# A change to a kernel

A Trainium2 kernel in raw Bass. Each change is traced through the code before it is run; then its result is given, and at the end why.

## The inputs

From the reference program:

~~~python
D_MODEL = 1024
BATCH = 1
SEQ = 256
DEPTH = 2
GRID_W = 64
CTX_LEN = 256
HEAD_DIM = 64
Q_BLOCK = 128
D_FF = 2816
N_MOD = 9
ROPE_BASE = 10000.0
EPS = 1e-6
NEG = -1e30
A_HEADS = 8
A_KV_HEADS = 2
A_WINDOW = 128
B_HEADS = 4
B_V_DIM = 2 * HEAD_DIM
C_HEADS = 8
C_Q_RANK = 768
C_KV_RANK = 256
C_NOPE = 64
C_ROPE = 32
C_V = 64
D_HEADS = 8
D_WIN_ROWS = 8
D_WIN_COLS = 16
N_EVEN = (DEPTH + 1) // 2
N_ODD = DEPTH // 2
AB_SPLITS = (A_HEADS * HEAD_DIM, B_HEADS * 2 * HEAD_DIM, A_KV_HEADS * HEAD_DIM, A_KV_HEADS * HEAD_DIM, B_HEADS * 2 * HEAD_DIM, B_HEADS * B_V_DIM)
AB_Q_WIDTH = AB_SPLITS[0] + AB_SPLITS[1]
AB_IN = sum(AB_SPLITS)
AB_OUT = A_HEADS * HEAD_DIM + B_HEADS * B_V_DIM
CD_SPLITS = (C_Q_RANK, D_HEADS * HEAD_DIM, C_KV_RANK + C_ROPE, D_HEADS * HEAD_DIM, D_HEADS * HEAD_DIM)
CD_Q_WIDTH = CD_SPLITS[0] + CD_SPLITS[1]
CD_IN = sum(CD_SPLITS)
CD_OUT = C_HEADS * C_V + D_HEADS * HEAD_DIM
NORM_EPS = 1e-6
D_FF_2 = 2752
A_HEADS_2 = 6
A_WIDTH = 384
def setup_inputs(seed=0):
    out = dict(first_inputs(seed))
    for name, value in second_inputs(seed + 1).items():
        if name != "x":
            out[name + "_2"] = value
    return out
def setup_inputs(seed=0):
    import zlib
    import numpy as np
    out = dict(_drawn_inputs(seed))
    spreads = {}
    factors = {'a_q_norm': 8.0,
     'a_k_norm': 8.0,
     'a_sink': 8.0,
     'b_q_norm': 4.565,
     'b_k_norm': 4.424,
     'b_lambda_q1': 6.615,
     'b_lambda_k1': 8.0,
     'b_lambda_q2': 5.075,
     'b_lambda_k2': 7.941,
     'c_q_a_norm': 8.0,
     'c_kv_a_norm': 5.801,
     'c_q_nope_norm': 8.0,
     'c_q_rope_norm': 8.0,
     'c_k_nope_norm': 8.0,
     'c_k_rope_norm': 8.0,
     'd_q_norm': 8.0,
     'd_k_norm': 8.0,
     'd_rpb': 3.79,
     'ffn1_norm_2': 2.958,
     'rwkv_k_k_2': 7.21,
     'rwkv_k_a_2': 4.365,
     'rwkv_ln_w_2': 5.464,
     'rwkv_ln_b_2': 8.0,
     'rwkv_vres_mu_2': 11.185,
     'rwkv_v0_2': 16.687,
     'dsa_kv_norm_2': 6.484,
     'ffn2_norm_2': 4.386,
     'final_norm_2': 7.886}
    for name, (base, spread) in spreads.items():
        noise = np.random.default_rng([zlib.crc32(name.encode()), seed]).standard_normal(out[name].shape)
        drawn = base * np.exp(spread * noise) if base else spread * noise
        out[name] = jnp.asarray(drawn.astype(out[name].dtype))
    for name, factor in factors.items():
        out[name] = (out[name] * factor).astype(out[name].dtype)
    return out
~~~

## The kernel

This version passes the check below. Parts that the changes do not touch are left out, as marked.

~~~python
from contextlib import ExitStack, contextmanager
import numpy as np
import concourse.bass as bass
from concourse import mybir
F32 = mybir.dt.float32
ALU = mybir.AluOpType
ACT = mybir.ActivationFunctionType
AX = mybir.AxisListType
P = 128
D = 1024
KD = D // P
T = 256
TC = 512
CH = 256
CHUNK = KD * CH
WEIGHT_SLOTS = 4
N_MOD = 9
# ... lines 18 to 23 stand in the diff
NEG = -1e30
# ... lines 25 to 34 left out
LORA, MV = 9, 25
# ... lines 36 to 38 left out
def param_layout():
# ... lines 40 to 48 left out
    for n, w in widths:
# ... lines 50 to 55 stand in the diff
SHARED2 = [("cosr", T), ("sinr", T), ("retm", 4 * 384), ("prodm", 512), ("levelm", LEVELS * 128), ("scanm", 768),
           ("causal", 2 * T)]
class Hand:
    def __init__(self, eng, plan):
        self.eng, self.plan = eng, plan
        self.wait_ge = eng.wait_ge
        self.seen, self.per = {}, {}
        self.turn, self.stages, self.per_turn = None, 0, {}
        self.job = {"A": 0, "V": 0, "chunk": 0, "split": 0}
    def next(self, sem, n=1):
        self.seen[sem] = self.seen.get(sem, 0) + n
        return self.seen[sem] if self.turn is None or not self.per.get(sem) else self.turn * self.per[sem] + self.seen[sem]
    @contextmanager
    def repeat(self, turns, jobs, per=None):
        per = per or {}
        before = dict(self.seen)
        with self.eng.Fori(0, turns) as i:
            self.turn, self.per, self.per_turn = i, per, jobs
            yield i
        for sem, n in self.seen.items():
            assert n - before.get(sem, 0) == per.get(sem, 0), (sem, n - before.get(sem, 0))
        self.turn = None
        for sem, n in per.items():
            self.seen[sem] += n * (turns - 1)
        for kind, n in jobs.items():
            self.job[kind] += n * (turns - 1)
    def take(self, pool):
        self.job[pool] += 1
        return self.job[pool] - 1
    def _turns(self, value, kind="A"):
        return value if self.turn is None else self.turn * (self.per_turn[kind] // 4) + value
    def opens(self, job):
        return self._turns(job // 4 + 1)
    def fills(self, job):
        return self._turns(job // 4 + 1)
    def frees(self, job):
        return self._turns(job // 4 + 2)
    def lands(self, chunk):
        value = 16 * (chunk // WEIGHT_SLOTS + 1)
        return value if self.turn is None else self.turn * (4 * self.per_turn["chunk"]) + value
    def splits(self, chunk):
        return self._turns(chunk // WEIGHT_SLOTS + 2, "chunk")
    def uses(self, split):
        return split if self.turn is None else self.turn * self.per_turn["split"] + split
# ... lines 100 to 105 left out
def build(nc, A, stop=None):
# ... lines 107 to 109 left out
    with ctx:
        def sb(name, shape):
            return ctx.enter_context(nc.sbuf_tensor(name, shape, F32))
        def sem(name):
            return ctx.enter_context(nc.semaphore(name))
# ... lines 115 to 118 left out
        bmod = sb("bmod", [P, 2, 144])
        cT = sb("cT", [P, KD, 32])
# ... lines 121 to 132 left out
        h_lo = over("h_lo", arena_at, [P, KD, TC])
# ... lines 134 to 137 left out
        banks = {p: [ctx.enter_context(nc.psum_tensor(f"bank{p}{b}", [P, 512], F32)) for b in range(4)] for p in "AV"}
        full = {p: [sem(f"full_{p}{b}") for b in range(4)] for p in "AV"}
        freed = {p: [sem(f"freed_{p}{b}") for b in range(4)] for p in "AV"}
        landed = [sem(f"chunk_landed{s}") for s in range(WEIGHT_SLOTS)]
        used = [sem(f"chunk_used{s}") for s in range(WEIGHT_SLOTS)]
        s_par, s_x, s_tab, s_tab2 = sem("params_in"), sem("x_in"), sem("tables1_in"), sem("tables2_in")
        s_bias, s_biasroom, s_room = sem("biases_in"), sem("biases_room"), sem("tables2_room")
        s_out, s_vdone = sem("out_stored"), sem("out_ready")
        v_self, a_self, pe_self = sem("vector_step"), sem("scalar_step"), sem("tensor_step")
        v_pe, a_pe = sem("vector_made_operand"), sem("scalar_made_operand")
        v_a, a_v = sem("vector_made_for_scalar"), sem("scalar_made_for_vector")
        v_g, g_pe = sem("vector_made_for_pool"), sem("pool_made_operand")
        mod_turn = sem("modulation_turn")
        x_made, h_made = sem("x_tiles_made"), sem("h_tile_made")
        head_summed = sem("index_head_summed")
        split_used, hi_made = sem("split_used"), sem("leading_part_made")
        plan = {"writer": None}
        def par(name, i=0, n=1, rows=slice(0, P)):
            at = PK[name][0] + i
            return pk[rows, at:at + n]
        cat = {}
# ... lines 159 to 177 left out
        squares, _ = room(0, KD, TC)
        silb, _end = room(20480, 4, TC)
        hid32, _end = room(_end, 2, TC)
        rsum, _ = room(22528, TC)
        assert _end <= 24064
        cond_rows, _ = room(0, 4, CH)
        side_mods, _ = room(24064, 4 * N_MOD * 4)
        side_rows, _ = room(24064 + 4 * N_MOD * 4, 2, CH)
        def groups(n):
            return [(0, 0)] if n == T else [(0, 0), (1, T)]
        def pe_norm(pe, n):
            pe.stage()
            j = pe.take("V")
            pe.wait_ge(freed["V"][j % 4], pe.opens(j))
            bank = banks["V"][j % 4]
            stream.let_go()
            for k in range(KD):
                if k % 2 == 0:
# ... lines 196 to 214 stand in the diff
                out = silb[:, k % 4, :] if split else hT[:, k, :]
                if affine:
                    for g, o in groups(n):
                        ins = act.eng.activation(out[:, o:o + T], out[:, o:o + T], ACT.Identity,
                                                 bias=mods[:, 8 * (affine - 1) + k, g:g + 1],
                                                 scale=mods[:, 8 * affine + k, g:g + 1])
                if split:
                    if affine:
                        ins.then_inc(a_self, 1)
                        act.wait_ge(a_self, act.next(a_self))
                    act.eng.activation(h_hi[:, k, 0:n], out[:, 0:n], ACT.Copy).then_inc(a_v, 1)
                else:
                    ins.then_inc(h_made, 1)
        def act_first(act, S, i):
            c, sp = plan[S["name"]]["chunk"] + i, plan[S["name"]]["split"] + i
# ... lines 230 to 251 left out
        def pe_split(pe, S, chunk, out, cols, tokens, rows=False, first=False):
# ... lines 253 to 266 left out
        def pe_split_tile(pe, S, chunk, c, w, n, first=False):
            j = pe.take("A")
            pe.wait_ge(freed["A"][j % 4], pe.opens(j))
            pe_split(pe, S, chunk, banks["A"][j % 4][0:w, 0:n], slice(c, c + w), slice(0, n),
                     first=first).then_inc(full["A"][j % 4], 1)
        def pe_split_rows(pe, S, chunk, c, w, n):
            for tt in range(n // P):
                j = pe.take("A")
# ... lines 275 to 288 stand in the diff
        def act_root(act, job, out, over, eps):
            act.wait_ge(full["V"][job % 4], act.fills(job))
            bank = banks["V"][job % 4]
# ... lines 292 to 300 stand in the diff
            v.wait_ge(v_self, v.next(v_self))
            for k in range(KD + 2 * bool(split)):
                if k < KD:
                    out = silb[:, k % 4, 0:n] if split else hT[:, k, 0:n]
                    if affine:
                        ins = v.eng.tensor_tensor(out, xT[:, k, 0:n], rsum[:, 0:n], ALU.mult)
                    else:
                        ins = v.eng.scalar_tensor_tensor(out, xT[:, k, 0:n], par(gain, k), rsum[:, 0:n], ALU.mult, ALU.mult)
                    if affine or split:
                        ins.then_inc(v_self, 1)
                        v.wait_ge(v_self, v.next(v_self))
                        v.eng.sem_inc(v_a, 1)
                    elif gain != "final":
                        ins.then_inc(h_made, 1)
                if split and k >= 2:
                    v.wait_ge(a_v, v.next(a_v))
                    v.eng.tensor_tensor(split["h_lo"][:, k - 2, 0:n], silb[:, (k - 2) % 4, 0:n], h_hi[:, k - 2, 0:n].bitcast(F32),
                                        ALU.subtract).then_inc(h_made, 1)
            if gain == "final":
                ins.then_inc(s_vdone, 1)
        class Stream:
            def __init__(self):
                self.pending, self.held = None, None
            def next(self, pe):
                c = pe.job["chunk"]
                pe.job["chunk"] += 1
                pe.wait_ge(landed[c % WEIGHT_SLOTS], pe.lands(c))
                self.pending, self.held = self.held, c % WEIGHT_SLOTS
                return ring[:, c % WEIGHT_SLOTS, :]
            def mm(self, pe, out, lhsT, rhs, start, stop):
                ins = pe.eng.matmul(out, lhsT, rhs, start=start, stop=stop)
                if self.pending is not None:
                    ins.then_inc(used[self.pending], 1)
                    self.pending = None
                return ins
            def let_go(self):
                self.pending, self.held = self.held, None
        stream = Stream()
        def by_k(chunk, kt=KD, w=CH):
            return chunk[:, 0:kt * w].rearrange("p (k c) -> p k c", k=kt)
        def segment(cols):
            out = []
            for c in range(0, cols, CH):
                tiles = [(q, min(P, cols - c - q)) for q in range(0, min(CH, cols - c), P)]
# ... lines 345 to 352 stand in the diff
                hi, lo = w
                a, b = rhs
                pairs = ((lo, a), (hi, b), (hi, a))
                for q, (l, r) in enumerate(pairs):
                    ins = pe.eng.matmul(out, l[wc], r, start=start and q == 0, stop=stop and q == 2)
                    if first and q == 0:
                        ins.then_inc(split_used, 1)
                return ins
            def run(cols):
# ... lines 362 to 368 stand in the diff
                    if kind == "down":
                        if jobs is None:
                            jobs = []
                            for p in "AAAAVVVV":
                                j = pe.take(p)
                                pe.wait_ge(freed[p][j % 4], pe.opens(j))
                                jobs.append((p, j))
                            hidden_at = 0
                        pe.wait_ge(v_pe, pe.next(v_pe))
                    pe.wait_ge(used[c % WEIGHT_SLOTS], pe.splits(c))
                    if kind == "down":
                        w = [m[:, b, :].rearrange("p (r c) -> p r c", r=2) for m in (w_hi, w_lo)]
                        for q, (_, rows) in enumerate(tiles):
# ... lines 382 to 391 left out
                    w = [m[:, b, :].rearrange("p (k c) -> p k c", k=KD) for m in (w_hi, w_lo)]
                    p = "A" if kind == "gate" else "V"
                    for q, (col, width) in enumerate(tiles):
                        j = pe.take(p)
                        pe.wait_ge(freed[p][j % 4], pe.opens(j))
                        for k in range(KD):
                            if i == 0 and q == 0:
                                pe.wait_ge(h_made, h_tiles[k])
# ... lines 400 to 415 stand in the diff
                        for _, w in tiles:
                            j = act.take("A")
                            act.wait_ge(full["A"][j % 4], act.fills(j))
                            act.eng.activation(silb[0:w, j % 4, 0:n], banks["A"][j % 4][0:w, 0:n],
                                               ACT.Silu).then_inc(freed["A"][j % 4], 1)
                    if kind == "up":
                        for q, (_, w) in enumerate(tiles):
                            act.wait_ge(v_a, act.next(v_a))
# ... lines 424 to 446 stand in the diff
                                            ALU.mult).then_inc(freed["V"][jv % 4], 1)
                        v.wait_ge(freed["V"][jv % 4], v.frees(jv))
                        v.eng.sem_inc(v_a, 1)
                    for q, (_, w) in enumerate(tiles):
                        v.wait_ge(a_v, v.next(a_v))
                        v.eng.tensor_tensor(hid_lo[0:w, at, 0:n], hid32[0:w, q, 0:n], hid_hi[0:w, at, 0:n].bitcast(F32),
                                            ALU.subtract).then_inc(v_self, 1)
                        v.wait_ge(v_self, v.next(v_self))
# ... lines 455 to 461 stand in the diff
            for c, (p, j) in enumerate(jobs):
                v.wait_ge(full[p][j % 4], v.fills(j))
                bank = banks[p][j % 4]
                for g, o in groups(n):
                    s = 0.5 if m is None else 1.0 if m == "one" else mods[:, 8 * m + c, g:g + 1]
                    ins = v.eng.scalar_tensor_tensor(xT[:, c, o:o + T], bank[:, o:o + T], s, xT[:, c, o:o + T],
                                                     ALU.mult, ALU.add)
                ins.then_inc(freed[p][j % 4], 1)
                v.wait_ge(freed[p][j % 4], v.frees(j))
                if last and c % 2:
                    v.eng.sem_inc(x_made, 1)
        def pe_tiles(pe, chunk, kt, plan_, rhs_of, first=False):
            for q, (c, w, n) in enumerate(plan_):
                j = pe.take("A")
                pe.wait_ge(freed["A"][j % 4], pe.opens(j))
# ... lines 477 to 482 left out
        def pe_rows(pe, chunk, kt, c, w, n, lhs_of):
            for tt in range(n // P):
                j = pe.take("A")
                pe.wait_ge(freed["A"][j % 4], pe.opens(j))
# ... lines 487 to 490 left out
        def act_out(act, dst, rows=slice(0, P), width=None, func=ACT.Copy, bias=None, scale=1.0, skip=0):
# ... lines 492 to 494 left out
            src = bank[rows, skip:width]
            if len(dst.shape) == 3:
                src = src.rearrange("p (a b) -> p a b", a=dst.shape[1])
# ... lines 498 to 516 left out
                    for q in range(len(it["tiles"])):
                        ins = pe.eng.matmul(bank[:, 0:it["n"]], ones[it["size"]], sq[i % 2][:, q * it["n"]:(q + 1) * it["n"]],
                                            start=q == 0, stop=q == len(it["tiles"]) - 1)
# ... lines 520 to 522 left out
                for tile in it["tiles"]:
# ... lines 524 to 535 left out
                    rot[i - 1] = [base + q for q in range(len(items[i - 1]["tiles"]))]
                    base += len(items[i - 1]["tiles"])
            return norm, rot, base
        def act_heads(act, items, sq, rt):
            act.stage()
            norm, _, _ = heads_jobs(items, act.job["V"])
# ... lines 542 to 549 left out
                for q, tile in enumerate(items[i]["tiles"]):
# ... lines 551 to 559 left out
        def vec_heads(v, items, rt, inv_t, rot_t):
            v.stage()
            norm, rot, end = heads_jobs(items, v.job["V"])
# ... lines 563 to 570 left out
                    for q, tile in enumerate(it["tiles"]):
# ... lines 572 to 576 left out
                        elif q == len(it["tiles"]) - 1:
# ... lines 578 to 580 left out
                    for _ in it["tiles"]:
                        v.eng.sem_inc(v_pe, 1)
            def rotate(i):
                it = items[i]
                n = it["n"]
                for q, tile in enumerate(it["tiles"]):
                    v.wait_ge(full["V"][rot[i][q] % 4], v.fills(rot[i][q]))
                    bank = banks["V"][rot[i][q] % 4]
                    _, cos, sin = it["rot"]
                    v.eng.tensor_tensor(rot_t[:, 0:n], bank[:, 0:n], cat[sin][:, 0:n], ALU.mult).then_inc(freed["V"][rot[i][q] % 4], 1)
# ... lines 591 to 602 left out
        def item(tiles, n, size, over=None, gains=None, rot=None):
            return {"tiles": tiles, "n": n, "size": size, "over": over or size, "gains": gains, "rot": rot}
# ... lines 605 to 628 left out
        def pe_att(pe, gs, W, side=0):
            pe.stage()
            us = flat(gs)
            for st in att_steps(gs, side):
                u = st["front"]
                if u is not None:
                    for parts in us[u][2]["maps"]:
                        j = pe.take("V")
                        pe.wait_ge(freed["V"][j % 4], pe.opens(j))
                        bank = banks["V"][j % 4]
                        for i, (q, k) in enumerate(parts):
# ... lines 640 to 652 stand in the diff
                    j = pe.take("A")
                    pe.wait_ge(freed["A"][j % 4], pe.opens(j))
                    bank = banks["A"][j % 4]
                    pe.wait_ge(v_pe, pe.next(v_pe))
# ... lines 657 to 659 left out
                if st["group"] is not None:
                    g = st["group"]
                    pe.wait_ge(freed["A"][turned % 4], pe.frees(turned))
                    jo = pe.take("A")
                    pe.wait_ge(freed["A"][jo % 4], pe.opens(jo))
# ... lines 665 to 667 left out
                    for c, val in enumerate(gs[g]["vals"]):
                        ins = pe.eng.matmul(bank[r, 0:n], val, W["pT"][:, g % 2, c, 0:n], start=c == 0,
                                            stop=c == len(gs[g]["vals"]) - 1)
                    ins.then_inc(full["A"][jo % 4], 1)
# ... lines 672 to 684 stand in the diff
            act.stage()
            us = flat(gs)
            jobs, end = att_jobs(gs, act.job["A"], side)
            scores = act.job["V"]
            for st in att_steps(gs, side):
                u = st["front"]
                if st["rows"] is not None:
                    c, j = st["rows"], jobs["rows", st["rows"]]
                    act.job["chunk"] += 1
                    act.wait_ge(full["A"][j % 4], act.fills(j))
                    act.eng.activation(side_rows[:, c % 2, :], banks["A"][j % 4][:, 0:CH], ACT.Copy).then_inc(freed["A"][j % 4], 1)
# ... lines 696 to 733 left out
        def vec_att(v, gs, W, side=0):
            v.stage()
            us = flat(gs)
            jobs, end = att_jobs(gs, v.job["A"], side)
            v.job["chunk"] += side
            for u in range(len(us) + DEEP - 1):
# ... lines 740 to 765 left out
                if done >= 0:
# ... lines 767 to 771 left out
                    st = W["st"]
# ... lines 773 to 847 left out
        bias1, _ = room(16000, 16, T)
# ... lines 849 to 902 left out
        gate, s1 = room(s1, 3, T)
# ... lines 904 to 920 left out
        U, _ = room(s3 - 2 * 12 * P, 384)
        SA, _ = room(s3 - 2 * 12 * P + 384, 384)
        S, _ = room(s3 - 2 * 12 * P + 768, 2, 192)
# ... lines 924 to 949 left out
        def pe_mod(pe):
            pe.stage()
            stream.let_go()
            pe.wait_ge(a_pe, pe.next(a_pe))
            jm = pe.take("V")
# ... lines 955 to 961 stand in the diff
                    j = pe.take("A")
                    pe.wait_ge(freed["A"][j % 4], pe.opens(j))
                    for k in range(KD):
                        g = slice(32 * (k % 4), 32 * (k % 4) + 32)
# ... lines 966 to 969 left out
                for c, j in enumerate(jobs):
                    pe.wait_ge(freed["A"][j % 4], pe.frees(j))
                    for t in range(2):
                        ins = stream.mm(pe, banks["V"][jm % 4][:, bass.ds(i * 16 + 4 * c + 2 * t, 2)],
                                        cond_rows[:, c, t * P:(t + 1) * P], cat["sel"], True, True)
                ins.then_inc(mod_turn, 1)
# ... lines 976 to 982 stand in the diff
                    act.wait_ge(full["A"][j % 4], act.fills(j))
                    act.eng.activation(cond_rows[:, c, :], banks["A"][j % 4][:, 0:CH], ACT.Copy).then_inc(freed["A"][j % 4], 1)
# ... lines 985 to 1000 stand in the diff
            pe.stage()
            for c in range(KD):
                if c % 2 == 0:
                    w = by_k(stream.next(pe))
                p = "A" if c < 4 else "V"
                j = pe.take(p)
                pe.wait_ge(freed[p][j % 4], pe.opens(j))
# ... lines 1008 to 1033 left out
        def act_mix0(act):
            act.stage()
            items = rope_items0()
            norm, _, _ = heads_jobs(items, act.job["V"])
# ... lines 1038 to 1099 left out
        def act_mix1(act):
            act.stage()
            items = items1a()
            norm, _, _ = heads_jobs(items, act.job["V"])
# ... lines 1104 to 1117 left out
            norm, _, _ = heads_jobs(items, act.job["V"])
# ... lines 1119 to 1451 left out
        def vec_mix2(v, l):
# ... lines 1453 to 1485 left out
                E.tensor_scalar(w2[:, t, :], bank[:, 0:T], 1e-24, None, ALU.max).then_inc(freed["V"][j % 4], 1)
# ... lines 1487 to 1540 left out
                E.tensor_tensor(k_[:, t, :], bank[:, 0:T], v_[:, t, :], ALU.mult).then_inc(freed["V"][j % 4], 1)
# ... lines 1542 to 1557 left out
            for lev in range(LEVELS):
# ... lines 1559 to 1570 left out
                for m in ([Xh, XTh] if lev < LEVELS - 1 else [XTh]):
                    for q in range(3):
# ... lines 1573 to 1575 left out
                        dst = m[:, 2 * q:2 * q + 2, :]
                        E.tensor_tensor(dst, dst, bank[:, :].rearrange("p (a b) -> p a b", a=2), ALU.add).then_inc(freed["V"][j % 4], 1)
# ... lines 1578 to 1592 left out
                    E.tensor_copy(dst[o, :], bank[o, 0:384]).then_inc(freed["V"][j % 4], 1)
# ... lines 1594 to 1602 left out
                    E.tensor_tensor(S1, bank[:, 0:192], S[:, ci % 2, :], ALU.add).then_inc(freed["V"][j % 4], 1)
# ... lines 1604 to 1617 left out
                E.scalar_tensor_tensor(yr[:, t, :], bank[:, 0:T], -1.0 / 64, yr[:, t, :], ALU.mult, ALU.add).then_inc(freed["V"][j % 4], 1)
# ... lines 1619 to 1662 left out
        def _(eng):
            pe = Hand(eng, plan)
            plan["writer"] = pe
            for p in "AV":
                for b in range(4):
                    eng.sem_inc(freed[p][b], 1)
            eng.wait_ge(s_par, 16 * 4)
            pe.wait_ge(v_pe, pe.next(v_pe))
            j = pe.take("V")
            pe.wait_ge(freed["V"][j % 4], pe.opens(j))
            bank = banks["V"][j % 4]
# ... lines 1674 to 1686 stand in the diff
                pe_norm(pe, TC)
                pe_mix0(pe)
            ffn("f0b", TC, F1)
            ffn("f1a", TC, F1)
# ... lines 1691 to 1705 left out
        def _(eng):
            act = Hand(eng, plan)
            for dst, src in ((pk, "pack"), (const, "const"), (bmod, "bmod"), (cT, "cT")):
                eng.dma_start(dst[:], A[src]).then_inc(s_par, 16)
            eng.dma_start(xT[:], A["xT"]).then_inc(s_x, 16)
            eng.dma_start(shared[:, 0:sum(w for _, w in SHARED)], A["tab1"]).then_inc(s_tab, 16)
            eng.wait_ge(s_par, 16 * 4)
            act.wait_ge(v_a, act.next(v_a))
            eng.activation(small[:, 5:7], small[:, 5:7], ACT.Exp).then_inc(a_v, 1)
            eng.activation(cT[:], cT[:], ACT.Silu).then_inc(a_self, 1)
            act.wait_ge(a_self, act.next(a_self))
# ... lines 1717 to 1728 stand in the diff
                act.stage()
            ffn("f0b", TC, F1, 7)
            ffn("f1a", TC, F1, 1)
# ... lines 1732 to 1746 left out
        def _(eng):
# ... lines 1748 to 1751 left out
            v.eng.tensor_tensor(small[:, 3:4], lam[:, 2:3], lam[:, 3:4], ALU.mult).then_inc(v_pe, 1)
            eng.tensor_scalar(small[:, 4:5], par("sub"), 1.0 - LAM_INIT, None, ALU.mult)
            j = v.take("V")
            v.wait_ge(full["V"][j % 4], v.fills(j))
            bank = banks["V"][j % 4]
            eng.tensor_copy(small[:, 5:7], bank[:, 0:2]).then_inc(freed["V"][j % 4], 1)
            v.wait_ge(freed["V"][j % 4], v.frees(j))
            eng.sem_inc(v_a, 1)
            v.wait_ge(a_v, v.next(a_v))
            eng.tensor_tensor(small[:, 7:8], small[:, 5:6], small[:, 6:7], ALU.subtract).then_inc(v_self, 1)
            v.wait_ge(v_self, v.next(v_self))
# ... lines 1763 to 1783 stand in the diff
                eng.sem_inc(s_biasroom, 1)
                vec_mix1(v)
                eng.sem_inc(s_room, 1)
            ffn("f1b", T, F1, 7, None, 8)
            if on("g0a"):
                eng.wait_ge(s_tab2, 16)
            for l in range(2):
# ... lines 1791 to 1794 left out
                ffn(f"g{l}b", T, F2, None, f"n2_{l}", None)
            if on("end"):
                vec_norm(v, T, None, "final")
        @block.gpsimd
        def _(eng):
            g = Hand(eng, plan)
            if on("mix0"):
                pool_rest(g, SPLIT0, 9)
            if on("mix1"):
                eng.wait_ge(s_biasroom, 1)
                eng.dma_start(bias1, A["bias"]).then_inc(s_bias, 16)
# ... lines 1806 to 1808 left out
            for l in range(2):
                if on(f"mix{2 + l}"):
                    pool_rest(g, SPLIT2[l], 14)
                    first = plan[f"mix{2 + l}"] + 30 + (12 if l else 9) + 6
                    g.wait_ge(v_g, g.next(v_g))
                    for lev in range(LEVELS):
                        if lev:
                            g.wait_ge(full["A"][(first + 3 * lev - 1) % 4], g.fills(first + 3 * lev - 1))
# ... lines 1817 to 1821 left out
        def _(eng):
# ... lines 1823 to 1847 left out
def _columns(chunks, w, width=CH):
    kt = w.shape[0] // P
    for c in range(0, w.shape[1], width):
        part = w[:, c:c + width]
        out = np.zeros((P, kt, width), np.float32)
        out[:, :, :part.shape[1]] = part.reshape(kt, P, -1).transpose(1, 0, 2)
        flat = np.zeros((P, CHUNK), np.float32)
        flat[:, :kt * width] = out.reshape(P, -1)
        chunks.append(flat)
def _rows(chunks, w):
    for r in range(0, w.shape[0], CH):
        out = np.zeros((2, P, D), np.float32)
# ... lines 1860 to 1870 stand in the diff
    heads = np.arange(512).reshape(8, 64)
# ... lines 1872 to 1878 stand in the diff
            pairs = np.concatenate([np.concatenate([heads[h], heads[h + 4]]) for h in range(4)])
            _columns(ch, np.concatenate([aq[:, pairs], bq, ak, bk, av, bv], axis=1))
            _columns(ch, I["w_mod"][1])
            _columns(ch, I["ab_w_out"][0])
# ... lines 1883 to 1922 left out
    for n, value in (("one", 1.0), ("eps", EPS), ("gn_eps", GN_EPS)):
# ... lines 1924 to 1962 left out
def _tables():
# ... lines 1964 to 1966 left out
    first = np.concatenate([am, *_axial(16), *_axial(8)], axis=1).astype(f32)
# ... lines 1968 to 1995 left out
def layout(inputs):
    I = {n: np.asarray(a) for n, a in inputs.items()}
    first, second = _tables()
# ... lines 1999 to 2010 left out
    A = {n: nc.dram_tensor(f"in_{n}", a.shape, F32, kind="ExternalInput").ap() for n, a in arrays.items()}
# ... lines 2012 to 2016 left out
~~~

## The check

Each version is built for the chip and then run in the instruction-level simulator with its race detector on. The run must end, and the outputs must be finite and agree with the reference within bounds. A version can fail by a data race, a semaphore race, a deadlock, NaN or inf, wrong values, a read of memory that it has not written, or a refusal by the build. The simulator fills memory that was never written with NaN and refuses most reads of bytes that still belong to an earlier tile. The race detector takes semaphore waits and drains, with what follows from them, as order. Queue order serves between TensorE's matmuls and transposes, except in the row-tile case below; on another engine it does not order a compute instruction's write after an earlier compute instruction's read, whatever the distance. It also counts as data races, when nothing orders them, two engines on one PSUM bank and 32-partition quadrant, reads included; two matmuls from different row tiles of one tiling mode into one bank and quadrant; and two Pool instructions in which different Q7 cores both read or both write the same 16 partitions, the cores being counted from each operand's start partition. A wait on an engine's compute instruction covers its earlier compute instructions. Most reads of SBUF or PSUM bytes last written under another tensor's name are refused, padding included.

## Change 1, to the kernel above

~~~diff
--- before.py
+++ after.py
@@ -18,6 +18,9 @@
 F1, F2 = 2816, 2752
 SEG = 1024
 SEG_TURNS = 2
+BESIDE = 8
+MOD_FIRST = 3
+MOD_CH = D // CH
 FR = mybir.dt.float32r
 EPS = 1e-6
 GN_EPS = 64e-5
@@ -50,6 +53,9 @@
         out[n] = (at, w)
         at += w
     return out, at
+def beside(cols):
+    n = 2 * -(-cols // CH)
+    return [1 + (0 < q <= BESIDE - n) for q in range(n)]
 CONST = [("ident", 128), ("ones128", 128), ("ones64", 128), ("ones32", 128), ("rot32", 128), ("rot16", 128),
          ("rot8", 128), ("sel", 2)]
 SHARED = [("amask", 512), ("cosh", TC), ("sinh", TC), ("cosm", TC), ("sinm", TC)]
@@ -196,19 +202,20 @@
                     pe.wait_ge(a_pe, pe.next(a_pe))
                 ins = stream.mm(pe, bank[:, 0:n], ones[128], squares[:, k, 0:n], k == 0, k == KD - 1)
             ins.then_inc(full["V"][j % 4], 1)
-        FFN = {"h_lo": h_lo}
+        FFN = {"h_lo": h_lo, "ahead": 0}
+        FFN_SIDE = {"h_lo": h_lo, "ahead": 1}
         SPLIT0 = {"name": "split0", "hi": w_hi, "h_lo": over("mix0_h_lo", arena_at + 4 * 16384, [P, KD, TC]),
                   "lo": [over("mix0_w_lo0", arena_at + 4 * (ARENA - CHUNK), [P, CHUNK]),
                          over("mix0_w_lo1", arena_at + 4 * 20480, [P, CHUNK])]}
         def act_norm(act, n, affine, split=None):
             act.stage()
-            if split is FFN:
-                act_hi(act, 0)
+            if split in (FFN, FFN_SIDE):
+                act_hi(act, split["ahead"], 0)
             for k in range(0, KD, 2):
                 act.wait_ge(x_made, act.next(x_made))
                 act.eng.activation(squares[:, k:k + 2, 0:n], xT[:, k:k + 2, 0:n], ACT.Square).then_inc(a_pe, 1)
             act_root(act, act.take("V"), rsum[:, 0:n], D, par("eps"))
-            if split and split is not FFN:
+            if split and split not in (FFN, FFN_SIDE):
                 act_first(act, split, 0)
             for k in range(KD if affine or split else 0):
                 act.wait_ge(v_a, act.next(v_a))
@@ -275,14 +282,14 @@
                 pe.wait_ge(freed["A"][j % 4], pe.opens(j))
                 pe_split(pe, S, chunk, banks["A"][j % 4][:, 0:w], slice(c, c + w), slice(tt * P, tt * P + P),
                          rows=True).then_inc(full["A"][j % 4], 1)
-        def act_hi(act, ahead):
-            c, sp = act.job["chunk"] + ahead, act.job["split"] + ahead
+        def act_hi(act, ahead, split):
+            c, sp = act.job["chunk"] + ahead, act.job["split"] + split
             act.wait_ge(landed[c % WEIGHT_SLOTS], act.lands(c))
             if sp:
                 act.wait_ge(split_used, act.uses(sp))
             act.eng.activation(w_hi[:, sp % 2, :], ring[:, c % WEIGHT_SLOTS, :], ACT.Copy).then_inc(hi_made, 1)
-        def vec_lo(v, ahead):
-            c, sp = v.job["chunk"] + ahead, v.job["split"] + ahead
+        def vec_lo(v, ahead, split):
+            c, sp = v.job["chunk"] + ahead, v.job["split"] + split
             v.wait_ge(hi_made, v.next(hi_made))
             v.eng.tensor_tensor(w_lo[:, sp % 2, :], ring[:, c % WEIGHT_SLOTS, :], w_hi[:, sp % 2, :].bitcast(F32),
                                 ALU.subtract).then_inc(used[c % WEIGHT_SLOTS], 1)
@@ -292,9 +299,9 @@
             act.eng.activation(out, bank[:, 0:out.shape[1]], ACT.Sqrt, bias=eps, scale=1.0 / over).then_inc(freed["V"][job % 4], 1)
         def vec_norm(v, n, affine=None, gain=None, split=None):
             v.stage()
-            if split is FFN:
+            if split in (FFN, FFN_SIDE):
                 v.seen[hi_made] = v.job["split"]
-                vec_lo(v, 0)
+                vec_lo(v, split["ahead"], 0)
             j = v.take("V")
             v.wait_ge(freed["V"][j % 4], v.frees(j))
             v.eng.reciprocal(rsum[:, 0:n], rsum[:, 0:n]).then_inc(v_self, 1)
@@ -345,8 +352,28 @@
                 out += [("gate", tiles), ("up", tiles)]
             return out + [("down", [(q, min(P, cols - c - q)) for q in range(0, min(CH, cols - c), P)])
                           for c in range(0, cols, CH)]
-        PER_SEG = {"A": 12, "V": 12, "chunk": 12, "split": 12}
-        def pe_ffn(pe, n, f):
+        def per_segment(side):
+            return {"A": 12 + 2 * BESIDE * side, "V": 12, "chunk": 12 + BESIDE * side, "split": 12}
+        def sides(cols, side):
+            return (beside(cols) if side else []) + [0] * 12
+        def pe_side_rows(pe):
+            w = by_k(stream.next(pe))
+            j = pe.take("A")
+            pe.wait_ge(freed["A"][j % 4], pe.opens(j))
+            for k in range(KD):
+                g = slice(32 * (k % 4), 32 * (k % 4) + 32)
+                ins = stream.mm(pe, banks["A"][j % 4][g, 0:CH], cT[:, k, :], w[:, k, :], k < 4, k >= 4)
+            ins.then_inc(full["A"][j % 4], 1)
+            return j
+        def pe_side_sums(pe, rows, i):
+            pe.wait_ge(freed["A"][rows % 4], pe.frees(rows))
+            j = pe.take("A")
+            pe.wait_ge(freed["A"][j % 4], pe.opens(j))
+            for t in range(2):
+                ins = stream.mm(pe, banks["A"][j % 4][:, 2 * t:2 * t + 2], side_rows[:, i % 2, t * P:(t + 1) * P],
+                                cat["sel"], True, True)
+            ins.then_inc(full["A"][j % 4], 1)
+        def pe_ffn(pe, n, f, side=False):
             pe.stage()
             h_tiles = [pe.next(h_made) for _ in range(KD)]
             def products(out, w, wc, rhs, start, stop, first):
@@ -362,7 +389,14 @@
                 hidden_at = 0
                 jobs = None
                 chunks = segment(cols)
+                waiting, turned = [], 0
                 for i, (kind, tiles) in enumerate(chunks):
+                    for q, rows in enumerate(waiting):
+                        if q == 0:
+                            stream.let_go()
+                        pe_side_sums(pe, rows, turned)
+                        turned += 1
+                    waiting = [pe_side_rows(pe) for _ in range(sides(cols, side)[i])]
                     c, b = pe.job["chunk"], pe.job["split"] % 2
                     pe.job["chunk"] += 1
                     pe.job["split"] += 1
@@ -400,16 +434,32 @@
                             ins = products(banks[p][j % 4][0:width, 0:n], w, (slice(0, P), k, slice(col, col + width)),
                                            [m[:, k, 0:n] for m in (h_hi, h_lo)], k == 0, k == KD - 1, q == 0 and k == 0)
                         ins.then_inc(full[p][j % 4], 1)
-            with pe.repeat(SEG_TURNS, PER_SEG, {v_pe: 4}):
+            with pe.repeat(SEG_TURNS, per_segment(side), {v_pe: 4}):
                 run(SEG)
             run(f - SEG_TURNS * SEG)
-        def act_ffn(act, n, f):
+        def act_ffn(act, n, f, side=False):
             act.stage()
             def run(cols, end):
                 at, chunks = 0, segment(cols)
+                b = sides(cols, side)
+                rows, turned = 0, 0
                 for i, (kind, tiles) in enumerate(chunks):
+                    for _ in range(b[i - 1] if i else 0):
+                        j = act.take("A")
+                        act.wait_ge(full["A"][j % 4], act.fills(j))
+                        at_ = 4 * (MOD_FIRST * MOD_CH + turned)
+                        dst = side_mods[:, at_ + 4 * BESIDE * SEG_TURNS:at_ + 4 * BESIDE * SEG_TURNS + 4] if act.turn is None else \
+                            side_mods[:, bass.ds(act.turn * (4 * BESIDE) + at_, 4)]
+                        act.eng.activation(dst, banks["A"][j % 4][:, 0:4], ACT.Copy).then_inc(freed["A"][j % 4], 1)
+                        turned += 1
+                    for _ in range(b[i]):
+                        j = act.take("A")
+                        act.wait_ge(full["A"][j % 4], act.fills(j))
+                        act.eng.activation(side_rows[:, rows % 2, :], banks["A"][j % 4][:, 0:CH], ACT.Copy).then_inc(freed["A"][j % 4], 1)
+                        rows += 1
+                    act.job["chunk"] += b[i]
                     if not end or i < len(chunks) - 1:
-                        act_hi(act, 1)
+                        act_hi(act, 1 + (b[i + 1] if i < len(chunks) - 1 else b[0]), 1)
                     act.job["chunk"] += 1
                     act.job["split"] += 1
                     if kind == "gate":
@@ -424,23 +474,27 @@
                             act.eng.activation(hid_hi[0:w, at, 0:n], hid32[0:w, q, 0:n], ACT.Copy).then_inc(a_v, 1)
                             at += 1
                 act.job["A"] += 4
-            with act.repeat(SEG_TURNS, PER_SEG, {v_a: 8}):
+            with act.repeat(SEG_TURNS, per_segment(side), {v_a: 8}):
                 run(SEG, False)
             run(f - SEG_TURNS * SEG, True)
-        def vec_ffn(v, n, f, m):
+        def vec_ffn(v, n, f, m, side=False):
             v.stage()
             def run(cols, end):
                 at, chunks = 0, segment(cols)
-                a0 = v.job["A"]
+                b = sides(cols, side)
                 for i, (kind, tiles) in enumerate(chunks):
+                    v.job["chunk"] += b[i]
+                    v.job["A"] += b[i] + (b[i - 1] if i else 0)
                     if not end or i < len(chunks) - 1:
-                        vec_lo(v, 1)
+                        vec_lo(v, 1 + (b[i + 1] if i < len(chunks) - 1 else b[0]), 1)
                     v.job["chunk"] += 1
                     v.job["split"] += 1
+                    if kind == "gate":
+                        gates = [v.take("A") for _ in tiles]
                     if kind != "up":
                         continue
                     for q, (_, w) in enumerate(tiles):
-                        jv, ja = v.take("V"), v.take("A")
+                        jv, ja = v.take("V"), gates[q]
                         v.wait_ge(freed["A"][ja % 4], v.frees(ja))
                         v.wait_ge(full["V"][jv % 4], v.fills(jv))
                         v.eng.tensor_tensor(hid32[0:w, q, 0:n], silb[0:w, ja % 4, 0:n], banks["V"][jv % 4][0:w, 0:n],
@@ -455,7 +509,7 @@
                         at += 1
                     v.eng.sem_inc(v_pe, 1)
                 add_to_x(v, [("A", v.take("A")) for _ in range(4)] + [("V", v.take("V")) for _ in range(4)], n, m, end)
-            with v.repeat(SEG_TURNS, PER_SEG, {hi_made: 12, a_v: 8, v_self: 8}):
+            with v.repeat(SEG_TURNS, per_segment(side), {hi_made: 12, a_v: 8, v_self: 8}):
                 run(SEG, False)
             run(f - SEG_TURNS * SEG, True)
         def add_to_x(v, jobs, n, m, last):
@@ -640,13 +694,7 @@
                             ins = pe.eng.matmul(bank[:, 0:us[u][2]["nk"]], q, k, start=i == 0, stop=i == len(parts) - 1)
                         ins.then_inc(full["V"][j % 4], 1)
                 if st["rows"] is not None:
-                    w = by_k(stream.next(pe))
-                    jr = pe.take("A")
-                    pe.wait_ge(freed["A"][jr % 4], pe.opens(jr))
-                    for k in range(KD):
-                        g = slice(32 * (k % 4), 32 * (k % 4) + 32)
-                        ins = stream.mm(pe, banks["A"][jr % 4][g, 0:CH], cT[:, k, :], w[:, k, :], k < 4, k >= 4)
-                    ins.then_inc(full["A"][jr % 4], 1)
+                    jr = pe_side_rows(pe)
                 if st["turned"] is not None:
                     u = st["turned"]
                     un = us[u][2]
@@ -672,13 +720,7 @@
                 if st["turned"] is not None:
                     turned = j
                 if st["sums"] is not None:
-                    pe.wait_ge(freed["A"][rows % 4], pe.frees(rows))
-                    js = pe.take("A")
-                    pe.wait_ge(freed["A"][js % 4], pe.opens(js))
-                    for t in range(2):
-                        ins = pe.eng.matmul(banks["A"][js % 4][:, 2 * t:2 * t + 2], side_rows[:, st["sums"] % 2, t * P:(t + 1) * P],
-                                            cat["sel"], start=True, stop=True)
-                    ins.then_inc(full["A"][js % 4], 1)
+                    pe_side_sums(pe, rows, st["sums"])
                 if st["rows"] is not None:
                     rows = jr
         def act_att(act, gs, W, side=0):
@@ -955,7 +997,7 @@
             pe.wait_ge(freed["V"][jm % 4], pe.opens(jm))
             if stream.pending is not None:
                 stream.mm(pe, banks["V"][jm % 4][0:32, 0:32], cT[:, 0, :], cT[:, 0, :], True, True)
-            with pe.repeat(9, {"A": 4, "chunk": 4}) as i:
+            with pe.repeat(MOD_FIRST, {"A": 4, "chunk": 4}) as i:
                 jobs = []
                 for c in range(4):
                     w = by_k(stream.next(pe))
@@ -976,7 +1018,7 @@
             pe.eng.sem_inc(full["V"][jm % 4], 1)
         def act_mod(act):
             act.stage()
-            with act.repeat(9, {"A": 4, "chunk": 4}):
+            with act.repeat(MOD_FIRST, {"A": 4, "chunk": 4}):
                 for c in range(4):
                     j = act.take("A")
                     act.job["chunk"] += 1
@@ -985,16 +1027,18 @@
         def vec_mod(v):
             v.stage()
             j = v.take("V")
-            v.wait_ge(mod_turn, v.next(mod_turn, N_MOD))
-            vec_mods(v, 0, banks["V"][j % 4][:, 0:144])
+            v.wait_ge(mod_turn, v.next(mod_turn, MOD_FIRST))
+            vec_mods(v, 0, banks["V"][j % 4], 0, MOD_FIRST)
             v.eng.sem_inc(freed["V"][j % 4], 1)
-        def vec_mods(v, l, src):
+        def vec_mods(v, l, src, first, end):
             m2 = mods[:, :, :].rearrange("p a b -> p (a b)")
-            v.eng.tensor_tensor(m2, src, bmod[:, l, :], ALU.add).then_inc(v_self, 1)
+            r = slice(16 * first, 16 * end)
+            v.eng.tensor_tensor(m2[:, r], src[:, r], bmod[:, l, r], ALU.add).then_inc(v_self, 1)
             v.wait_ge(v_self, v.next(v_self))
             for m, add, mul in ((1, 1.0, 1.0), (4, 1.0, 1.0), (7, 1.0, 1.0), (2, 0.0, 0.5), (8, 0.0, 0.5)):
-                seg = m2[:, 16 * m:16 * m + 16]
-                ins = v.eng.tensor_scalar(seg, seg, add, mul, ALU.add, ALU.mult)
+                if first <= m < end:
+                    seg = m2[:, 16 * m:16 * m + 16]
+                    ins = v.eng.tensor_scalar(seg, seg, add, mul, ALU.add, ALU.mult)
             ins.then_inc(v_self, 1)
             v.wait_ge(v_self, v.next(v_self))
         def pe_out(pe, n, rhs_of):
@@ -1674,13 +1718,13 @@
             eng.matmul(bank[:, 0:2], ones[128], small[:, 2:4], start=True, stop=True).then_inc(full["V"][j % 4], 1)
             def splits_from(pe, name):
                 plan[name] = {"chunk": pe.job["chunk"], "split": pe.job["split"], "h": pe.seen[h_made] + KD}
-            def ffn(name, n, f):
+            def ffn(name, n, f, side=False):
                 if on(name):
                     pe_norm(pe, n)
-                    pe_ffn(pe, n, f)
+                    pe_ffn(pe, n, f, side)
             if on("mod0"):
                 pe_mod(pe)
-            ffn("f0a", TC, F1)
+            ffn("f0a", TC, F1, True)
             if on("mix0"):
                 eng.wait_ge(s_tab, 16)
                 splits_from(pe, "split0")
@@ -1717,12 +1761,12 @@
             if on("mod0"):
                 eng.sem_inc(a_pe, 1)
                 act_mod(act)
-            def ffn(name, n, f, m):
+            def ffn(name, n, f, m, side=False):
                 if on(name):
-                    act_norm(act, n, m, split=FFN)
-                    act_ffn(act, n, f)
+                    act_norm(act, n, m, split=FFN_SIDE if side else FFN)
+                    act_ffn(act, n, f, side)
             eng.wait_ge(s_x, 16)
-            ffn("f0a", TC, F1, 1)
+            ffn("f0a", TC, F1, 1, True)
             if on("mix0"):
                 act_norm(act, TC, 4, SPLIT0)
                 act_mix0(act)
@@ -1763,21 +1807,24 @@
             eng.tensor_scalar(small[:, 1:2], small[:, 7:8], LAM_INIT, -1.0, ALU.add, ALU.mult).then_inc(v_self, 1)
             v.wait_ge(v_self, v.next(v_self))
             eng.wait_ge(s_x, 16)
-            def ffn(name, n, f, affine, gain, m):
+            def ffn(name, n, f, affine, gain, m, side=False):
                 if on(name):
-                    vec_norm(v, n, affine, gain, split=FFN)
-                    vec_ffn(v, n, f, m)
+                    vec_norm(v, n, affine, gain, split=FFN_SIDE if side else FFN)
+                    vec_ffn(v, n, f, m, side)
             if on("mod0"):
                 vec_mod(v)
             eng.sem_inc(x_made, KD // 2)
-            ffn("f0a", TC, F1, 1, None, 2)
+            ffn("f0a", TC, F1, 1, None, 2, True)
             if on("mix0"):
                 eng.wait_ge(s_tab, 16)
+                j = v.job["A"] - 5
+                v.wait_ge(freed["A"][j % 4], v.frees(j))
+                vec_mods(v, 0, side_mods, MOD_FIRST, N_MOD)
                 vec_norm(v, TC, 4, split=SPLIT0)
                 vec_mix0(v)
             ffn("f0b", TC, F1, 7, None, 8)
             if on("mod1"):
-                vec_mods(v, 1, side_mods)
+                vec_mods(v, 1, side_mods, 0, N_MOD)
             ffn("f1a", TC, F1, 1, None, 2)
             if on("mix1"):
                 vec_norm(v, TC, 4)
@@ -1860,11 +1907,15 @@
         part = w[r:r + CH]
         out.reshape(-1, D)[:part.shape[0]] = part
         chunks.append(out.transpose(1, 0, 2).reshape(P, -1))
-def _ffn(chunks, g, u, d):
+def _ffn(chunks, g, u, d, side=None):
     for s in range(0, g.shape[1], SEG):
-        for c in range(s, min(s + SEG, g.shape[1]), CH):
-            _columns(chunks, g[:, c:c + CH])
-            _columns(chunks, u[:, c:c + CH])
+        n = min(SEG, g.shape[1] - s)
+        before = beside(n) if side else []
+        for q, c in enumerate(range(s, s + n, CH)):
+            for i, w in enumerate((g, u)):
+                for _ in range(before[2 * q + i] if side else 0):
+                    chunks.append(side.pop(0))
+                _columns(chunks, w[:, c:c + CH])
         _rows(chunks, d[s:s + SEG])
 def _stream(I):
     ch = []
@@ -1872,7 +1923,9 @@
     for l in range(2):
         if l == 0:
             _columns(ch, I["w_mod"][0])
-        _ffn(ch, I["ffn1_w_gate"][l], I["ffn1_w_up"][l], I["ffn1_w_down"][l])
+            side = ch[MOD_FIRST * MOD_CH:]
+            del ch[MOD_FIRST * MOD_CH:]
+        _ffn(ch, I["ffn1_w_gate"][l], I["ffn1_w_up"][l], I["ffn1_w_down"][l], None if l else side)
         if l == 0:
             w = I["ab_w_in"][0]
             aq, bq, ak, av, bk, bv = np.split(w, np.cumsum([512, 512, 128, 128, 512]), axis=1)
~~~

### Trace

1. Hunks in order.
   - Constants `BESIDE = 8`, `MOD_FIRST = 3`, `MOD_CH = 4`, and `beside(cols)`.
   - `FFN`/`FFN_SIDE` carry "ahead"; `act_norm`/`vec_norm` test membership; `act_hi`/`vec_lo` take separate chunk and split offsets (`landed`, `split_used`, `hi_made`, `used`).
   - `PER_SEG` becomes `per_segment(side)`; new `sides`, `pe_side_rows`, `pe_side_sums` (A banks, `cT`, `side_rows`).
   - `pe_ffn`, `act_ffn`, `vec_ffn` weave side chunks into the FFN (A jobs, `side_mods`, ring slots).
   - `pe_att` calls the new helpers.
   - Modulation loops run 3 turns; `vec_mods` takes a range of modulations; the queue bodies pass `side`.
   - `_ffn`/`_stream` reorder the weight chunks.

2. Counts. `beside(1024)`: n = 8, all ones, 8 side chunks. `beside(768)`: n = 6, giving [1,2,2,1,1,1], again 8. Two looped segments and the rest make 24, and 36 − 12 = 24 chunks of `w_mod[0]` remain. `_ffn` pops them in the same places, and `side` is empty at the end. `sides` has at least as many entries as there are steps, so `b[i]` stays in range.

3. Membership tests. Does `split in (FFN, FFN_SIDE)` confuse dictionaries? `SPLIT0` has more keys than `FFN`, so equality is false on length. `FFN` and `FFN_SIDE` share the `h_lo` object and differ in "ahead". Each branch is selected correctly.

4. Shortened modulation. `pe_mod` loops 3 turns with 4 chunks each, and `vec_mod` waits for `mod_turn` 3. Columns 0 to 47 of the bank are written and `r = slice(0, 48)` reads just those. The f0a norm uses modulations 0 and 1 and `add_to_x` uses 2, all present. For the second call, first = 3 handles m = 4, 7, 8, so `ins` is bound either way.

5. Side destinations. Looped: `bass.ds(act.turn * 32 + 48 + 4 * turned, 4)` covers columns 48 to 111. The rest adds 64: 112 to 143. All 144 columns fit. `side_rows` alternates by parity; ACT waits for the earlier sums' `full` before overwriting a slot, so PE's read of it has ended.

6. Ring release in the doubled part. Take side chunk 0, split 1, sides 2 and 3, split 4, sides 5 and 6, split 7. At step 1 ACT's `act_hi` wants chunk 7 in slot 3, held by chunk 3. PE releases chunk 3 at step 2, by `stream.let_go()` and the first sum. That sum needs the row copies, which ACT issues before `act_hi`, and A bank 2, freed by the Silu of step 0. No cycle here. In the 1024 segments each gate or up step has one side chunk, and the slack is greater.

7. Counters in the looped segment. PE takes on A, per turn: 8 rows, 8 sums, 8 gates, 4 downs = 28, equal to `12 + 2 * BESIDE * side`. On V it takes 8 ups and 4 downs = 12. Chunks: 20, a multiple of 4, so slots repeat; `lands` adds 80 per turn, which is 5 landings of 16 per slot. `splits` uses kind "chunk", adding 5. Those hold. The vector side counts `b[i] + b[i - 1]` plus gates and downs, also 28.

8. Bank thresholds inside the loop. `opens`, `fills` and `frees` each call `self._turns(...)` with no kind, and the definition is `def _turns(self, value, kind="A")` returning `self.turn * (self.per_turn[kind] // 4) + value`. The job number alone is passed, so the pool is not known there. Before the change A and V both had 12, so 12 // 4 = 3 served both. Now A gives 28 // 4 = 7, while a V bank is still used only 3 times per turn. Are the V waits affected?

9. PE's V jobs: 0 is the lambda sum, 1 is `pe_mod`, 2 is the norm, so the first up job is 3. In `pe_ffn`, `p = "A" if kind == "gate" else "V"` and `pe.wait_ge(freed[p][j % 4], pe.opens(j))`. In turn 0 the value for job 3 is 3 // 4 + 1 = 1, met by the initial `eng.sem_inc(freed[p][b], 1)`. Jobs 3 to 14 belong to this turn; bank 3 serves 3, 7 and 11, and each frees once, leaving `freed["V"][3]` at 4.

10. In turn 1 the same instruction waits for 1 × 7 + 1 = 8. The true value for the bank being open is 4. Can anything else raise it? The increments on V banks during the FFN come from the `hid32` multiply and `add_to_x`, both following `full["V"]`, which only PE's products raise. PE sits before those products, so `freed["V"][3]` stays at 4.

11. The others then stop too. Vector at its first up of turn 1 waits on `full["V"][3]` for 7 + 1 = 8 while it holds 3; ACT waits on `v_a` for the up, and the ring stops when its slots are not released. The A banks, with 7 per turn, are right, so PE gets through the first gate of turn 1 and stops at its up. No printed line redefines the thresholds, and the diff leaves class `Hand` untouched.

12. Is an earlier failure visible? In turn 0 the added ACT copies read A banks after `full`, PE's reads of `side_rows` follow `freed["A"]`, and the column tiles written by `pe_side_rows` are four quadrants from full-K operands, so they are not row tiles. The arena's remaining layout is left out, so an overlap with `side_rows` cannot be judged; the verdict does not rest on it.

13. Also checked: `vec_mods` before mix0 waits with `v.job["A"] - 5`. The rest segment ends with the sum s7 and four down jobs, so minus 5 names s7, and that wait covers ACT's earlier copies. It lies outside the loop and would be sound, but the run does not get there.

14. Weighing: the V thresholds advance by 7 per turn against 3 real uses. This is met on every schedule at the second turn of the first FFN, before any output. The forecast is a hang, with PE waiting for a freed count that depends on its own later matmuls.

Verdict before the run: it deadlocks (chance of passing: 3 in 100).

### Result

The version deadlocked.

~~~text
DeadlockException: Deadlock detected!
simulate(): machine quiescent with 43 timeline(s) still parked — deadlock:
  core 0 I-15829: parked on SemWait { wait: SyncWait { sync_type: semaphore, id: 146, ant_name: Some("split_used"), wait_mode: sem_ge_reg, wait_value: None, wait_reg: Some("Activation_tmp_15826") }, receive_overhead_ns: 8 }
  core 0 I-19885: parked on SemWait { wait: SyncWait { sync_type: semaphore, id: 147, ant_name: Some("leading_part_made"), wait_mode: sem_ge_reg, wait_value: None, wait_reg: Some("DVE_tmp_19882") }, receive_overhead_ns: 7 }
  core 0 I-25999: parked on SemWait { wait: SyncWait { sync_type: semaphore, id: 147, ant_name: Some("leading_part_made"), wait_mode: sem_ge_imm, wait_value: Some(34), wait_reg: None }, receive_overhead_ns: 35 }
  core 0 I-26427: parked on SemWait { wait: SyncWait { sync_type: semaphore, id: 122, ant_name: Some("chunk_used2"), wait_mode: sem_ge_reg, wait_value: None, wait_reg: Some("SP_tmp_26277") }, receive_overhead_ns: 0 }
  core 0 I-314: parked on SemWait { wait: SyncWait { sync_type: semaphore, id: 115, ant_name: Some("freed_V3"), wait_mode: sem_ge_reg, wait_value: None, wait_reg: Some("PE_tmp_311") }, receive_overhead_ns: 29 }
[cut]
~~~

## Trying a fix

Steps 8 to 10 found this fault. PE's I-314, parked on `freed_V3` through `PE_tmp_311`, is the first up of turn 1: it asks for 8 and four is reached. The repair must give V waits 12 // 4 = 3 per turn and leave A its 7.

~~~diff
--- before.py
+++ after.py
@@ -91,10 +91,10 @@
     def _turns(self, value, kind="A"):
         return value if self.turn is None else self.turn * (self.per_turn[kind] // 4) + value
-    def opens(self, job):
-        return self._turns(job // 4 + 1)
-    def fills(self, job):
-        return self._turns(job // 4 + 1)
-    def frees(self, job):
-        return self._turns(job // 4 + 2)
+    def opens(self, job, pool="A"):
+        return self._turns(job // 4 + 1, pool)
+    def fills(self, job, pool="A"):
+        return self._turns(job // 4 + 1, pool)
+    def frees(self, job, pool="A"):
+        return self._turns(job // 4 + 2, pool)
     def lands(self, chunk):
         value = 16 * (chunk // WEIGHT_SLOTS + 1)
@@ -406,5 +406,5 @@
                             for p in "AAAAVVVV":
                                 j = pe.take(p)
-                                pe.wait_ge(freed[p][j % 4], pe.opens(j))
+                                pe.wait_ge(freed[p][j % 4], pe.opens(j, p))
                                 jobs.append((p, j))
                             hidden_at = 0
@@ -428,5 +428,5 @@
                     for q, (col, width) in enumerate(tiles):
                         j = pe.take(p)
-                        pe.wait_ge(freed[p][j % 4], pe.opens(j))
+                        pe.wait_ge(freed[p][j % 4], pe.opens(j, p))
                         for k in range(KD):
                             if i == 0 and q == 0:
@@ -497,8 +497,8 @@
                         jv, ja = v.take("V"), gates[q]
                         v.wait_ge(freed["A"][ja % 4], v.frees(ja))
-                        v.wait_ge(full["V"][jv % 4], v.fills(jv))
+                        v.wait_ge(full["V"][jv % 4], v.fills(jv, "V"))
                         v.eng.tensor_tensor(hid32[0:w, q, 0:n], silb[0:w, ja % 4, 0:n], banks["V"][jv % 4][0:w, 0:n],
                                             ALU.mult).then_inc(freed["V"][jv % 4], 1)
-                        v.wait_ge(freed["V"][jv % 4], v.frees(jv))
+                        v.wait_ge(freed["V"][jv % 4], v.frees(jv, "V"))
                         v.eng.sem_inc(v_a, 1)
                     for q, (_, w) in enumerate(tiles):
@@ -515,5 +515,5 @@
         def add_to_x(v, jobs, n, m, last):
             for c, (p, j) in enumerate(jobs):
-                v.wait_ge(full[p][j % 4], v.fills(j))
+                v.wait_ge(full[p][j % 4], v.fills(j, p))
                 bank = banks[p][j % 4]
                 for g, o in groups(n):
@@ -522,5 +522,5 @@
                                                      ALU.mult, ALU.add)
                 ins.then_inc(freed[p][j % 4], 1)
-                v.wait_ge(freed[p][j % 4], v.frees(j))
+                v.wait_ge(freed[p][j % 4], v.frees(j, p))
                 if last and c % 2:
                     v.eng.sem_inc(x_made, 1)
~~~

All printed V waits inside the FFN loops now advance by 3 per turn, in the products, the multiply and `add_to_x`; A waits keep 7, and loops without V jobs keep the default. Outside a loop the pool changes nothing. The remaining risk is a second fault that the deadlock hid: ring slots in the doubled part, which recount as free, or an overlap of `side_rows` with arena tensors in left-out lines. Passing is likely. Chance of passing: 86 in 100.

The patched version failed with a data race.

~~~text
RaceCondition: Single-core race (core 0)
WRITE(mix0_w_lo0_56) without proper synchronization with prior op READ(arena) which is DVE instruction #152, but this WRITE is only synchronized with DVE instructions through #151.
Prior Instruction I-20191 : DVE TensorTensor wait:S[freed_A1]>=24 out=[dt.float32@mods_set+48:[[144, 128], [1, 96]]] in=[dt.float32@arena_set+24112:[[25616, 128], [1, 96]], dt.float32@bmod_set+48:[[288, 128], [1, 96]]] op=AluOpType.add  update:S[vector_step]++1
Current Instruction I-26007 :  PL TensorTensor wait:S[leading_part_made]>=34 out=[dt.float32r@mix0_w_lo0_56_set:[[2048, 128], [1, 2048]]] in=[dt.float32@ring_set+2048:[[8192, 128], [1, 2048]], dt.float32@w_hi_53_set:[[4096, 128], [1, 2048]]] op=AluOpType.subtract  update:S[chunk_used1]++1
  F
~~~

### A second try, on top of the first

The run shows that the first fault is gone: the looped FFN and mix0's start are reached, and a race that the deadlock hid now shows. DVE's I-20191 is the add of `vec_mods(v, 0, side_mods, MOD_FIRST, N_MOD)`, reading arena columns 24112 to 24207. Pool's I-26007 writes `mix0_w_lo0`, the last 2048 of the arena's 25616 columns, from 23568 on, so it covers them. Pool waits only for `hi_made` 34, the 33 splits of f0a plus one. ACT reaches that through `x_made` and PE's norm sum; `add_to_x` raised `x_made` before `vec_mods`, so the chain orders #151 at most. Change 1 set it off by adding this call. Pool must wait for the reading: `v_g` carries it, raised after `vec_mods` has waited for its own steps. Placing the call before `add_to_x`'s last increments would need more edits.

~~~diff
--- before.py
+++ after.py
@@ -1821,4 +1821,5 @@
                 v.wait_ge(freed["A"][j % 4], v.frees(j))
                 vec_mods(v, 0, side_mods, MOD_FIRST, N_MOD)
+                eng.sem_inc(v_g, 1)
                 vec_norm(v, TC, 4, split=SPLIT0)
                 vec_mix0(v)
@@ -1847,4 +1848,5 @@
             g = Hand(eng, plan)
             if on("mix0"):
+                g.wait_ge(v_g, g.next(v_g))
                 pool_rest(g, SPLIT0, 9)
             if on("mix1"):
~~~

Pool's first write to `mix0_w_lo0` now follows the add, and ACT's side copies and PE's sums were already ordered before `hi_made` 34. Vector needs nothing of Pool before that increment, so no cycle arises. Later `v_g` waits count through `g.next`, so one more on both sides agrees, unless a left-out line waits for a fixed value. A further hidden fault in mix0 or later is the main risk. Chance of passing: 84 in 100.

The patched version passed the check.

The run confirms both patches together; the patched version was not run on a chip. The `v_g` pair cures the race: Pool's first subtract for `SPLIT0` can no longer overtake the reading of `side_mods`. It gives up the overlap of that subtract with `vec_mods`, whose scaling steps it also awaits, though only the add reads the arena. Counting later `v_g` waits through `g.next` rested partly on left-out lines, as the try said.

## Why change 1 failed

The rule comes from the code: `opens`, `fills` and `frees` call `_turns` with its default, `kind="A"`, so inside `repeat` every bank wait advances by the A pool's jobs divided by 4. Equal counts in both pools were all that kept the V waits right before the change.

A chip would hang too, since no increment can meet the wait; the Trainium skill (Debugging Trainium Hangs) lists unsatisfiable semaphore waits as a cause.

The second fault has its own rule: a write on one engine needs a chain of waits that starts after the other engine's read of those bytes. A chain that leaves Vector at an earlier increment, as `x_made` does, covers nothing that Vector issues later. Before the change `vec_mod` took all of layer 0's modulations from a PSUM bank, so no such arena read stood in front of Pool's work for mix0.

The trace in hindsight. Steps 8 to 10 decided the deadlock, and they hold.

Step 11 is false twice. "Vector at its first up of turn 1 waits on `full["V"][3]`": `vec_lo` comes earlier, and the message shows it on `leading_part_made`. "ACT waits on `v_a` for the up": `act_hi` comes earlier, and ACT parks on `split_used`.

Step 13 is false in "would be sound". Its wait covers ACT's copies before the read, but nothing held back Pool's later write to the same bytes; the second run showed that race. Step 12 left the arena open for `side_rows` alone and did not ask about `side_mods`. The patched version needed both repairs.

To carry over. When a change makes two pools' counts per loop turn unequal, check every helper that scales wait values by the turn, and whether it knows which pool it serves. Recompute one second-turn threshold for each pool. For a read that the change adds, check the next writer of those bytes as well as the last one.
